# A change to a kernel

A Trainium2 kernel in raw Bass. Each change is traced through the code before it is run; then its result is given, and at the end why.

## The inputs

From the reference program:

~~~python
D_MODEL = 1024
BATCH = 1
SEQ = 512
DEPTH = 2
N_MIXERS = 2
N_NSA_LAYERS = (DEPTH + N_MIXERS - 1) // N_MIXERS
N_DIFF_LAYERS = DEPTH // N_MIXERS
REL_BUCKETS = 32
REL_MAX_DIST = 128
N_BIAS_MAPS = 16
NSA_HEADS = 16
NSA_GROUPS = 4
NSA_HPG = NSA_HEADS // NSA_GROUPS
NSA_HEAD_DIM = D_MODEL // NSA_HEADS
NSA_WIDTH = NSA_HEADS * NSA_HEAD_DIM
NSA_KV = NSA_GROUPS * NSA_HEAD_DIM
CMP_BLOCK = 32
CMP_STRIDE = 16
CMP_HIDDEN = 2 * NSA_HEAD_DIM
SEL_BLOCK = 64
SEL_TOPK = 8
WINDOW = 512
NSA_QBLOCK = 64
NSA_SPLIT_SIZES = [NSA_WIDTH] + [NSA_KV] * 6 + [3 * NSA_HEADS, NSA_WIDTH]
NSA_IN = sum(NSA_SPLIT_SIZES)
DIFF_HEADS = 8
DIFF_HALF = D_MODEL // (2 * DIFF_HEADS)
DIFF_VDIM = 2 * DIFF_HALF
DIFF_WIDTH = DIFF_HEADS * DIFF_VDIM
DIFF_IN = 4 * DIFF_WIDTH
DIFF_QBLOCK = 128
NEG = -1e30
BIG = 1e9
EPS = 1e-6
N_A_LAYERS = DEPTH // 2
N_B_LAYERS = DEPTH - N_A_LAYERS
HEAD_DIM = 64
RWKV_HEADS = D_MODEL // HEAD_DIM
DECAY_LORA = 64
AAA_LORA = 64
GATE_LORA = 160
def setup_inputs(seed=0):
    out = dict(first_inputs(seed))
    for name, value in second_inputs(seed + 1).items():
        if name != "x":
            out[name + "_2"] = value
    return out
def setup_inputs(seed=0):
    import zlib
    import numpy as np
    out = dict(_drawn_inputs(seed))
    spreads = {}
    factors = {'w_decay1_2': 8.0, 'w_decay2_2': 8.0, 'gn_b_2': 5.724, 'sinks_2': 8.0, 'conv_b_2': 5.84}
    for name, (base, spread) in spreads.items():
        noise = np.random.default_rng([zlib.crc32(name.encode()), seed]).standard_normal(out[name].shape)
        drawn = base * np.exp(spread * noise) if base else spread * noise
        out[name] = __import__('jax').numpy.asarray(drawn.astype(out[name].dtype))
    for name, factor in factors.items():
        out[name] = (out[name] * factor).astype(out[name].dtype)
    return out
~~~

## The kernel

This version passes the check below. Parts that the changes do not touch are left out, as marked.

~~~python
from contextlib import ExitStack
import numpy as np
import concourse.bass as bass
from concourse import mybir
ALU = mybir.AluOpType
ACT = mybir.ActivationFunctionType
AX = mybir.AxisListType.X
F32 = mybir.dt.float32
BF16 = mybir.dt.bfloat16
F32R = mybir.dt.float32r
P = 128
T = 512
NT = T // P
# ... lines 14 to 17 left out
HEADS, GROUPS, HPG, DH = 16, 4, 4, 64
# ... lines 19 to 21 left out
NCP = 32
CMP_K = CMP_BLOCK * DH // P
DIFF_HEADS = 8
# ... lines 25 to 30 left out
DECAY_SCALE = float(np.exp(-0.5))
BLK = 32
CH = 64
# ... lines 34 to 43 left out
    for part in range(3):
# ... lines 45 to 50 left out
C_MASKS = C_BAND + 2 * P
# ... lines 52 to 62 left out
    chunk, at = r // CH, r % CH
# ... lines 64 to 67 left out
    for at in (14, 46):
# ... lines 69 to 78 left out
class Env:
    RAW = 3
    PARTS = 3
# ... lines 82 to 89 left out
        self.ps = ctx.enter_context(nc.psum_tensor("ps", [P, 8, 512], F32))
        self.at = 0
# ... lines 92 to 105 left out
        self.stat = self.take(256)
# ... lines 107 to 130 left out
        self.rms_ready = self.sem("rms_ready")
# ... lines 132 to 152 left out
    def take(self, *shape, at=None):
        n = int(np.prod(shape))
        if at is None:
            at = self.at
            self.at += n + -n % 8
        assert at + n <= self.words, (at + n, self.words)
        self.buffers += 1
        v = self.nc.alloc_sbuf_tensor_at(f"buffer{self.buffers}", [P, n], F32, offset=self.arena_base + 4 * at)[:]
        if len(shape) == 2:
            v = v.rearrange("p (a b) -> p a b", a=shape[0])
        if len(shape) == 3:
            v = v.rearrange("p (a b c) -> p a b c", a=shape[0], b=shape[1])
        return v
    def take_r(self, name, a, b, at=None):
# ... lines 167 to 195 left out
        k, n, part = self.loads[ld][1:4]
# ... lines 197 to 204 left out
        src, k, n, _, _ = self.loads[ld]
# ... lines 206 to 257 left out
def project_features(env, pe, ld, rhs, g, cols=P, ready=None, tokens=slice(0, T), bank=None, between=None, lows=None):
# ... lines 259 to 278 left out
        mm = nc.tensor.matmul(out, lo[:, k, :], rhs[0][:, k, tokens], start=False, stop=(k == KD - 1))
# ... lines 280 to 282 left out
def project_tokens(env, pe, lds, lhs, g, kd=KD, elsewhere=0, turns=None, ready=None, ending=None, low_banks=None, places=(4, 5, 6, 7), free=None):
# ... lines 284 to 297 left out
    def lows(index, i, last=NT - 1):
# ... lines 299 to 308 left out
    def both(index, i, last=NT - 1):
        env.wait_lo(pe, lds[index])
        highs(index, i)
        lows(index, i, last)
    if g > elsewhere:
        pe.wait_ge(env.proj_taken, g - elsewhere)
    first, apart = 0, len(lds) - env.PARTS if banks == 2 else len(lds)
    if turns:
        first = 3
# ... lines 318 to 320 left out
        for index, i in ((0, 0), (0, 1), (0, 2), (1, 0), (1, 1), (1, 2), (2, 0),
                         (0, 3), (1, 3), (2, 1), (2, 2), (2, 3)):
# ... lines 323 to 331 left out
        first = 3
        for index in range(first):
# ... lines 334 to 337 left out
        for index in range(first):
            both(index, 0, 1)
            both(index, 1, 1)
    for index in range(first, apart):
# ... lines 342 to 356 left out
        for index, i in ((a, 0), (b, 0), (a, 1), (c, 0), (b, 1), (c, 1), (a, 2), (b, 2), (c, 2), (a, 3), (b, 3), (c, 3)):
# ... lines 358 to 360 left out
def load_tokens(env, w, c0, n, kd=KD):
# ... lines 362 to 370 left out
def load_features(env, w, c0, n, cols=P):
# ... lines 372 to 381 left out
        self.env = env
# ... lines 383 to 393 left out
        self.bias = env.take(HEADS, T, at=env.words - HEADS * T)
        at = env.area + KD * T + 2 * GROUPS * T
# ... lines 396 to 411 left out
        env, io, nc = self.env, self.env.io, self.env.nc
        for i, end in enumerate((1, 2, NT)):
# ... lines 414 to 420 left out
        for part in range(3):
# ... lines 422 to 441 left out
        env, nc = self.env, self.env.nc
# ... lines 443 to 449 left out
        env, nc = self.env, self.env.nc
# ... lines 451 to 473 left out
        for part in range(3):
# ... lines 475 to 478 left out
        env, nc = self.env, self.env.nc
# ... lines 480 to 487 left out
        env, nc = self.env, self.env.nc
# ... lines 489 to 495 left out
class Renorm:
    def __init__(self, env, g_row, u):
        self.env, self.g_row, self.u = env, g_row, u
# ... lines 499 to 507 left out
        env = self.env
        if self.g_row is not None:
            pool.dma_start(env.next_g, self.g_row.partition_broadcast(P)).then_inc(env.next_g_arrived, 16)
    def square(self, act, step, i):
        env, nc = self.env, self.env.nc
        step(nc.scalar.activation(env.uT[:, :, i * P:(i + 1) * P], env.x[:, i, :].rearrange("p (k t) -> p k t", t=P),
                                  ACT.Square, accum_out=self.ssq[:, i:i + 1]))
        nc.scalar.activation(self.rms[:, i:i + 1], self.ssq[:, i:i + 1], ACT.Sqrt, scale=1.0 / D,
                             bias=env.eps).then_inc(env.rms_ready, 1)
    def gain(self, dve, i):
        env, nc = self.env, self.env.nc
# ... lines 519 to 522 left out
        env, nc = self.env, self.env.nc
# ... lines 524 to 530 left out
    def unit(self, act, i):
        act.wait_ge(self.env.rstd_ready, self.n + i + 1)
        self.env.nc.scalar.activation(self.un[:, i, :], (self.env.x if self.g_row is None else self.un)[:, i, :], ACT.Copy,
                                      scale=self.rstd[:, i:i + 1]).then_inc(self.env.un_ready, 1)
    def turn(self, pe, i):
        env, nc = self.env, self.env.nc
# ... lines 537 to 544 left out
        env, nc = self.env, self.env.nc
# ... lines 546 to 548 left out
    def low(self, dve, i):
        env, nc = self.env, self.env.nc
# ... lines 551 to 559 left out
class Norm(Stage):
    def __init__(self, env, g_row, u, setup):
        super().__init__(env)
        self.norm, self.setup = Renorm(env, g_row, u), setup
# ... lines 564 to 567 left out
    def scalar(self, act, step):
        env, norm = self.env, self.norm
        act.wait_ge(self.setup.rows_zeroed, 1)
        env.nc.scalar.activation(env.sqrt_junk, env.eps, ACT.Sqrt)
        def square(i):
            act.wait_ge(self.setup.x_arrived[min(i, 2)], 16)
            norm.square(act, step, i)
# ... lines 575 to 595 left out
class Output(Stage):
    def __init__(self, env, w_out, g_row, oT, o=None, z=None, kd=KD, following=None, before=None, rows=None):
# ... lines 598 to 600 left out
        self.before = before
# ... lines 602 to 613 left out
        self.norm = Renorm(env, *following) if following else None
# ... lines 615 to 624 left out
        env, nc = self.env, self.env.nc
# ... lines 626 to 639 left out
        env = self.env
# ... lines 641 to 650 left out
        project_tokens(env, pe, self.lds, self.oT, self.g0, self.kd, elsewhere=elsewhere, turns=turns, ready=ready,
                       ending=ending, low_banks=low_banks)
# ... lines 653 to 669 left out
    def scalar(self, act, step):
        env, nc = self.env, self.env.nc
# ... lines 672 to 682 left out
        def square(i):
            act.wait_ge(env.proj_ready, self.g0 + 2 * i + 2)
            step(nc.scalar.activation(self.y[:, i, :].rearrange("p (b n) -> p b n", b=2),
                                      env.ps[:, 2 * i:2 * i + 2, :], ACT.Square, accum_out=self.ssq[:, i:i + 1]))
            nc.scalar.activation(self.rms[:, i:i + 1], self.ssq[:, i:i + 1], ACT.Sqrt, scale=1.0 / D,
                                 bias=env.eps).then_inc(env.yrms_ready, 1)
# ... lines 689 to 736 left out
        env = self.env
# ... lines 738 to 756 left out
    def vector(self, dve, step):
        env, nc = self.env, self.env.nc
# ... lines 759 to 771 left out
        def add(i):
# ... lines 773 to 810 left out
    def low(self, dve, k):
        env = self.env
# ... lines 813 to 827 left out
        at = D + 6 * width
# ... lines 829 to 831 left out
        env, nc = self.env, self.env.nc
# ... lines 833 to 844 left out
        project_features(env, pe, ld, u, g, cols=3 * HEADS, bank=self.m.GATE_BANK)
# ... lines 846 to 859 left out
        env, nc, m = self.env, self.env.nc, self.m
# ... lines 861 to 875 left out
        for (keys, (lds, g)), (kT, v) in zip(self.branches, ((m.ksT, m.vs), (m.kwT, m.vw))):
# ... lines 877 to 893 left out
class NsaCompressed(Stage):
# ... lines 895 to 918 left out
        self.s_ready, self.s_taken = env.sem("cs_ready"), env.sem("cs_taken")
        self.shifted, self.p_ready, self.p_scaled = env.sem("c_shifted"), env.sem("cp_ready"), env.sem("cp_scaled")
        self.pT_ready, self.pT_taken = env.sem("cpT_ready"), env.sem("cpT_taken")
        self.o_ready, self.o_taken = env.sem("co_ready"), env.sem("co_taken")
# ... lines 923 to 926 left out
    def tensor(self, pe):
        env, nc, m = self.env, self.env.nc, self.m
# ... lines 929 to 946 left out
        def bias(i):
# ... lines 948 to 963 left out
        _, g_gates = self.gates
# ... lines 965 to 1021 left out
    def scalar(self, act, step):
        env, nc, m = self.env, self.env.nc, self.m
        def split(k):
            env.split_hi(act, self.z[min(k, KD - 1)][0] + max(k - KD + 1, 0))
        def take(k):
            act.wait_ge(env.proj_ready, self.z[k][1] + 1)
            nc.scalar.activation(m.z[:, k, :], env.ps[:, k % 2, :], ACT.Silu).then_inc(env.proj_taken, 1)
# ... lines 1029 to 1038 left out
        nc.scalar.activation(m.hid[:, 0:P], env.ps[:, 6, 0:P], ACT.Silu,
                             bias=m.hid_bias[:, 0:1]).then_inc(self.hid_taken, 1)
# ... lines 1041 to 1044 left out
        nc.scalar.activation(m.hid[:, P:2 * P], env.ps[:, 7, 0:P], ACT.Silu,
                             bias=m.hid_bias[:, 2:3]).then_inc(self.hid_taken, 1)
# ... lines 1047 to 1051 left out
        for i in range(NT):
# ... lines 1053 to 1057 left out
            nc.scalar.activation(m.oT.rearrange("p (k b) t -> p b k t", b=2)[:, :, :, i * P:(i + 1) * P],
                                 env.ps[:, 3:5, :].rearrange("p b (k t) -> p b k t", t=P), ACT.Copy).then_inc(self.o_taken, 1)
    def vector(self, dve, step):
        env, nc, m = self.env, self.env.nc, self.m
        col = lambda n: m.cstat[:, n, :].rearrange("p (s h) -> p s h", s=2)
        heads = lambda x: x.rearrange("p s (h c) -> p s h c", c=NCP)
        wide = lambda c: c.unsqueeze(3).to_broadcast([P, 2, HEADS // 2, NCP])
        pc = heads(m.pc)
        def take(i):
            dve.wait_ge(self.bias_ready, i + 1)
            if i >= 2:
                dve.wait_ge(self.p_ready, i - 1)
            nc.vector.tensor_copy(m.sc[:, i % 2, :, :], env.ps[:, 6, :].rearrange("p (s c) -> p s c", s=2)).then_inc(self.bias_taken, 1)
            dve.wait_ge(self.bias_taken, i + 1)
            dve.wait_ge(self.s_ready, i + 1)
            for odd in range(2):
                part = m.sc[:, i % 2, :, :].rearrange("p s (h two c) -> p s h two c", two=2, c=NCP)[:, :, :, odd, :]
                add = nc.vector.tensor_tensor(part, env.ps[:, 7 - 5 * odd, 0:256].rearrange("p (s h c) -> p s h c", s=2, c=NCP),
                                              part, ALU.add)
            add.then_inc(self.s_taken, 1)
            dve.wait_ge(self.s_taken, i + 1)
# ... lines 1079 to 1098 left out
        for i in range(NT):
# ... lines 1100 to 1105 left out
            dve.wait_ge(self.p_ready, i + 1)
# ... lines 1107 to 1122 left out
        self.s_ready = s(prefix + "scores_ready")
        self.s_biased = s(prefix + "scores_biased")
        self.p_ready = s(prefix + "probs_ready")
        self.pT_ready = s(prefix + "probsT_ready")
        self.pT_copied = s(prefix + "probsT_copied")
        self.pv_done = s(prefix + "pv_done")
        self.o_taken = s(prefix + "o_taken")
class PairAttend(Attend):
    AHEAD = 3
    SLOTS = 4
# ... lines 1133 to 1142 left out
    def slot(self, u, st):
        return 2 * (u % self.SLOTS) + st
    def invert(self, dve, u):
        at = self.slot(u, 0)
        dve.wait_ge(self.p_ready, 2 * u + 2)
        self.env.nc.vector.reciprocal(self.m.scale[:, at:at + 2], self.m.psum[:, at:at + 2]).then_inc(self.inverse_ready, 1)
class NsaAttend(PairAttend):
# ... lines 1150 to 1161 left out
    def wait_banks_free(self, pe):
        pe.wait_ge(self.o_taken, KD)
    def tensor(self, pe):
        env, nc, m = self.env, self.env.nc, self.m
        n_pairs = len(self.pairs)
        halves = [slice(0, 64), slice(64, 128)]
        def scores(u):
            k, i, br = self.pairs[u]
            if u >= 2:
                pe.wait_ge(self.s_biased, 2 * (u - 2) + 2)
            for st, half in enumerate(halves):
                nc.tensor.matmul(self.banks(u)[:, st, 0:P * (i + 1)], m.qT[half, k, i * P:(i + 1) * P],
                                 (m.ksT, m.kwT)[br][half, k // 2, 0:P * (i + 1)],
                                 start=True, stop=True).then_inc(self.s_ready, 1)
# ... lines 1176 to 1185 left out
        def values(u):
# ... lines 1187 to 1189 left out
            if u % self.per == 0 and k >= 2:
                pe.wait_ge(self.o_taken, k - 1)
# ... lines 1192 to 1197 left out
            mm.then_inc(self.pv_done, 1)
        self.compressed.wait_taken(pe)
        for step in range(n_pairs + self.AHEAD + 1):
# ... lines 1201 to 1206 left out
    def scalar(self, act, step):
        env, nc, m = self.env, self.env.nc, self.m
        n_pairs = len(self.pairs)
        def exp(u, st):
            n, at = P * (self.pairs[u][1] + 1), self.slot(u, st)
            act.wait_ge(self.s_biased, 2 * u + st + 1)
            nc.scalar.activation(m.p[:, at, 0:n], m.p[:, at, 0:n], ACT.Exp, scale=-1.0, bias=m.nmax[:, at:at + 1],
                                 accum_out=m.psum[:, at:at + 1]).then_inc(self.p_ready, 1)
        def copy(u):
            n = P * (self.pairs[u][1] + 1)
            act.wait_ge(self.pT_ready, 2 * u + 2)
            if u >= 2:
                act.wait_ge(self.pv_done, u - 1)
            nc.scalar.activation(m.pT[u % 2][:, 1, 0:n], env.ps[:, 5, 0:n], ACT.Copy).then_inc(self.act_copied, 1)
# ... lines 1221 to 1239 left out
    def gpsimd(self, pool, step):
        nc, m = self.env.nc, self.m
        def scale(u):
# ... lines 1243 to 1250 left out
        def gated(k):
            pool.wait_ge(self.o_taken, k + 1)
            o = m.oT[:, k, :]
            nc.gpsimd.tensor_tensor(o, o, m.z[:, k, :], ALU.mult).then_inc(self.o_gated, 1)
        def low(k):
# ... lines 1256 to 1267 left out
    def vector(self, dve, step):
        env, nc, m = self.env, self.env.nc, self.m
        n_pairs = len(self.pairs)
        def bias(u, st):
            k, i, br = self.pairs[u]
            n, at = P * (i + 1), self.slot(u, st)
            dve.wait_ge(self.s_ready, 2 * u + st + 1)
            if u >= self.SLOTS:
                dve.wait_ge(self.pT_ready, 2 * (u - self.SLOTS) + st + 1)
            nc.vector.tensor_tensor_reduce(m.p[:, at, 0:n], self.banks(u)[:, st, 0:n],
                                           m.bias[:, 2 * k + st, T - n:T], -1.0, 1e38, ALU.add, ALU.min,
                                           m.nmax[:, at:at + 1]).then_inc(self.s_biased, 1)
        def copy(u):
            n = P * (self.pairs[u][1] + 1)
            dve.wait_ge(self.pT_ready, 2 * u + 1)
            if u >= 2:
                dve.wait_ge(self.pv_done, u - 1)
            nc.vector.tensor_copy(m.pT[u % 2][:, 0, 0:n], env.ps[:, 4, 0:n]).then_inc(self.pT_copied, 1)
        def take(k):
            dve.wait_ge(self.pv_done, self.per * (k + 1))
            o = m.oT[:, k, :]
            nc.vector.tensor_tensor(o, env.ps[:, 6 + k % 2, :], o, ALU.add).then_inc(self.o_taken, 1)
        for u in range(n_pairs + self.AHEAD):
            if u < n_pairs:
                bias(u, 0)
            if u >= self.AHEAD:
                copy(u - self.AHEAD)
            if u < n_pairs:
                bias(u, 1)
# ... lines 1297 to 1303 left out
        dve.wait_ge(self.o_taken, KD)
# ... lines 1305 to 1308 left out
class NsaMemory:
    STRIPS_LATE = 6
    GATE_BANK = 2
    def __init__(self, env, bias, setup):
        at = env.area
        def take(*shape):
            nonlocal at
            v = env.take(*shape, at=at)
            at += int(np.prod(shape))
            return v
        self.bias = bias
        self.hot, self.table3 = setup.hot, setup.table3
        self.qT = take(KD, T)
        self.ksT, self.kwT = take(GROUPS, T), take(GROUPS, T)
# ... lines 1323 to 1327 left out
        at = lo_at
        self.u = [env.take_r("nsa_u_hi", KD, T, at=env.uT_at), env.take_r("nsa_u_lo", KD, T, at=lo_at)]
        strips = bias[:, :, 0:2 * P]
# ... lines 1331 to 1333 left out
        self.kcmp = strips[:, 12, 0:GROUPS * NCP].rearrange("p (g c) -> p g c", c=NCP)
        self.hid = strips[:, 13, :]
        self.p = take(8, 512)
        self.pT = [env.take(2, 512, at=env.post_g_at), env.take(2, 512, at=env.pair_at)]
        assert at <= lo_at + KD * T
        small = Area(env, env.post_g_at)
        self.w2 = small(192)
        self.pe_rows = small(2, P)
        self.hid_bias = small(4)
        assert small.at <= env.post_g_at + D
        self.small_arrived = env.sem("small_arrived")
        small = Area(env, env.small_at)
        self.gate = small(NT, 3 * HEADS)
        self.cstat = small(3, HEADS)
        small = Area(env, env.stat_at + 64)
        self.nmax, self.psum, self.scale = small(8), small(8), small(8)
# ... lines 1350 to 1356 left out
    def __init__(self, env, at=None):
        self.env, self.at = env, env.area if at is None else at
# ... lines 1359 to 1363 left out
class DiffMemory:
    def __init__(self, env, bias):
        take = Area(env)
        self.bias = bias
        self.qT, self.kT, self.v = take(KD, T), take(KD, T), take(NT, D)
        self.u = [env.take_r("diff_u_hi", KD, T, at=env.uT_at), env.take_r("diff_u_lo", KD, T, at=take.at)]
        self.oT = [env.take_r("diff_o_hi", KD, T, at=env.area), env.take_r("diff_o_lo", KD, T, at=env.area + KD * T)]
        self.z = env.big.rearrange("p (k t) -> p k t", k=KD)
        self.p, self.pT = take(8, 512), take(2, 512)
        self.sq = take(2, 512)
        assert take.at <= env.words - HEADS * T, take.at
# ... lines 1375 to 1381 stand in the diff
    def __init__(self, env, m, attend):
        super().__init__(env)
        self.m, self.attend = m, attend
        w = env.io["diff_w_in"][0]
        self.k = load_features(env, w, D, D)
        self.z = load_features(env, w, 3 * D, D)
        self.v = load_tokens(env, w, 2 * D, D)
        self.q = load_features(env, w, 0, D)
# ... lines 1390 to 1396 left out
    def gpsimd(self, pool, step):
        for n, name in enumerate(("q1", "k1", "q2", "k2")):
# ... lines 1399 to 1401 left out
    def tensor(self, pe):
        env, u = self.env, self.m.u
# ... lines 1404 to 1412 left out
        for j, (ld, g) in enumerate(self.q):
            env.wait_bank(pe, g)
            project_features(env, pe, ld, u, g, bank=self.q_bank(j), between=first_scores if j == KD - 1 else None)
    def scalar(self, act, step):
        env, nc, m = self.env, self.env.nc, self.m
        env.split_hi(act, self.k[0][0])
        for j, (ld, g) in enumerate(self.k):
            env.split_hi(act, ld + 1)
            act.wait_ge(env.proj_ready, g + 1)
            nc.scalar.activation(m.kT[:, j, :], env.bank(g), ACT.Copy).then_inc(env.proj_taken, 1)
        for k, (ld, g) in enumerate(self.z):
            env.split_hi(act, ld + 1)
            act.wait_ge(env.proj_ready, g + 1)
            nc.scalar.activation(m.z[:, k, :], env.bank(g), ACT.Silu).then_inc(env.proj_taken, 1)
        act.wait_ge(self.dots_ready, 1)
        nc.scalar.activation(m.exps, m.dots, ACT.Exp).then_inc(self.exps_ready, 1)
# ... lines 1429 to 1434 left out
        for j, (ld, g) in enumerate(self.q):
            env.split_hi(act, min(ld + 1, self.q[-1][0]))
            act.wait_ge(env.proj_ready, g + 1)
            nc.scalar.activation(m.qT[:, j, :], env.ps[:, self.q_bank(j), :], ACT.Copy,
                                 scale=DH ** -0.5).then_inc(env.proj_taken, 1)
    def vector(self, dve, step):
        nc, m = self.env.nc, self.m
        dve.wait_ge(self.lq_arrived, 64)
        step(nc.vector.tensor_tensor_reduce(m.lprod, m.lq[:, 0, :], m.lq[:, 1, :], 1.0, 0.0, ALU.mult, ALU.add,
                                            m.dots[:, 0:1]))
        nc.vector.tensor_tensor_reduce(m.lprod, m.lq[:, 2, :], m.lq[:, 3, :], 1.0, 0.0, ALU.mult, ALU.add,
                                       m.dots[:, 1:2]).then_inc(self.dots_ready, 1)
        _, g = self.z[0]
        for k in range(KD):
            dve.wait_ge(self.env.proj_taken, g + k + 1)
            nc.vector.tensor_scalar(m.z[:, k, :], m.z[:, k, :], self.env.vec[:, V_SUBLN + k:V_SUBLN + k + 1], None,
                                    ALU.mult)
        dve.wait_ge(self.exps_ready, 1)
        step(nc.vector.tensor_tensor(m.lam, m.exps[:, 1:2], m.exps[:, 0:1], ALU.subtract))
        step(nc.vector.tensor_scalar(m.lam, m.lam, -LAMBDA_INIT, None, ALU.add))
# ... lines 1455 to 1463 stand in the diff
        s = env.sem
        self.ratio_ready, self.scaled, self.a_ready = s("diff_ratio_ready"), s("diff_second_scaled"), s("diff_combined")
# ... lines 1466 to 1472 stand in the diff
        pe.wait_ge(self.normed, 4 if k < 4 else 8)
    def slot(self, u):
# ... lines 1475 to 1509 stand in the diff
                self.scores(pe, step)
            if step == self.AHEAD:
                pe.wait_ge(env.proj_taken, self.queries + 1)
            if 0 <= step - self.AHEAD < n_units:
                turn(step - self.AHEAD)
            if step - self.AHEAD - 1 >= 0:
                values(step - self.AHEAD - 1)
    def scalar(self, act, step):
# ... lines 1518 to 1531 stand in the diff
            nc.scalar.activation(m.pT[:, u % 2, 0:n], env.ps[:, 4 + u % 2, 0:n], ACT.Copy).then_inc(self.pT_copied, 1)
        def square(b):
            act.wait_ge(self.o_taken, b + 1)
            if b >= 2:
                act.wait_ge(self.ms_ready, b - 1)
            nc.scalar.activation(m.sq[:, b % 2, :], self.four(b), ACT.Square).then_inc(self.squared, 1)
        def root(lot):
            first, end = self.LOTS[lot]
            act.wait_ge(self.ms_ready, end)
            nc.scalar.activation(m.nrstd[:, first:end, :], m.nstat[:, first:end, :], ACT.Sqrt).then_inc(self.rms_ready, 1)
        for u in range(n_units + self.AHEAD):
            if u in self.SPLITS:
                env.split_hi(act, self.ahead - 1 + self.SPLITS.index(u))
            if u < n_units:
# ... lines 1546 to 1588 stand in the diff
        def mean_square(b):
            dve.wait_ge(self.squared, b + 1)
            stat = m.nstat[:, b, :]
            step(nc.vector.tensor_reduce(stat, heads(m.sq[:, b % 2, :]), AX, ALU.add))
# ... lines 1593 to 1599 stand in the diff
        for u in range(n_units + self.AHEAD):
            if u < n_units:
# ... lines 1602 to 1631 stand in the diff
        super().__init__(env)
        self.layer, self.m = layer, m
        w = env.io["w_up_2"][layer]
        self.lds = []
        self.g0 = env.groups
        for j in range(FT):
            for half in range(2):
                self.lds += [ld for ld, _ in load_features(env, w, half * D_FF + j * P, P)]
        self.scaled, self.gelu_done, self.product_ready, self.act_hi_ready, self.act_done = m.signals
# ... lines 1641 to 1646 left out
    def tensor(self, pe):
        env, nc = self.env, self.env.nc
        for n, ld in enumerate(self.lds):
            project_features(env, pe, ld, self.m.u, self.g0 + n, tokens=LATE if n < 3 else slice(0, T))
    def col(self, which, half, j):
        at = V_CONV + 176 * self.layer + 44 * which + FT * half + j
# ... lines 1653 to 1655 left out
    def scalar(self, act, step):
        env, nc, m = self.env, self.env.nc, self.m
# ... lines 1658 to 1666 left out
        for j in range(FT):
            for half in range(2):
# ... lines 1669 to 1674 left out
                nc.scalar.activation(m.conv[:, 2 * (j % 2) + half, :], env.bank(g), ACT.Identity,
                                     scale=self.col(2, half, j), bias=self.col(3, half, j)).then_inc(self.scaled, 1)
# ... lines 1677 to 1684 left out
    def vector(self, dve, step):
        env, nc, m = self.env, self.env.nc, self.m
# ... lines 1687 to 1695 left out
        for j in range(FT):
            for half in range(2):
                g = self.g0 + 2 * j + half
                c = m.conv[:, 2 * (j % 2) + half, :]
                dve.wait_ge(self.scaled, 2 * (self.tiles_before + j) + half + 1)
                step(nc.vector.scalar_tensor_tensor(c[:, 1:T], env.bank(g)[:, 0:T - 1], self.col(1, half, j), c[:, 1:T],
                                                    ALU.mult, ALU.add))
                nc.vector.scalar_tensor_tensor(c[:, 2:T], env.bank(g)[:, 0:T - 2], self.col(0, half, j), c[:, 2:T],
                                               ALU.mult, ALU.add).then_inc(env.proj_taken, 1)
# ... lines 1705 to 1713 left out
        at = env.area
# ... lines 1715 to 1717 left out
        take = Area(env, env.big_at)
        self.conv, self.gelu = take(4, 512), take(2, 512)
        self.signals = [env.sem(name) for name in ("up_scaled", "gelu_done", "product_ready", "act_hi_ready", "act_done")]
class SwaMemory:
    def __init__(self, env):
        take = Area(env)
        lo_at = env.area + 2 * FT * T
        self.u = [env.take_r("swa_u_hi", KD, T, at=env.uT_at), env.take_r("swa_u_lo", KD, T, at=lo_at)]
        self.kT, self.v = take(GROUPS, T), take(NT, 256)
        self.q = take(KD, T)
        self.p, self.pT = take(8, 264), take(2, 2, 256)
        self.sinks, self.nsinks = take(HEADS), take(HEADS)
        self.nmax, self.psum, self.scale = take(8), take(8), take(8)
# ... lines 1731 to 1737 left out
        for ld, _ in self.keys:
# ... lines 1739 to 1743 left out
        env = self.env
        for ld, g in self.keys:
            project_features(env, pe, ld, self.m.u, g, tokens=LATE)
        project_tokens(env, pe, self.values[0], self.m.u, self.values[1], elsewhere=len(self.keys))
# ... lines 1748 to 1752 left out
        env, nc, m = self.env, self.env.nc, self.m
# ... lines 1754 to 1767 left out
class SwaProject(Stage):
# ... lines 1769 to 1772 left out
        for ld, _ in self.q:
# ... lines 1774 to 1784 left out
        env = self.env
# ... lines 1786 to 1792 left out
    def scalar(self, act, step):
        env, nc = self.env, self.env.nc
        env.split_hi(act, self.q[0][0])
        for j, (ld, g) in enumerate(self.q):
# ... lines 1797 to 1802 left out
            nc.scalar.activation(self.m.q[:, j, :], env.ps[:, self.q_bank(j), :], ACT.Copy,
                                 scale=DH ** -0.5).then_inc(env.proj_taken, 1)
# ... lines 1805 to 1810 left out
class SwaAttend(PairAttend):
# ... lines 1812 to 1829 left out
    def scores(self, pe, u):
        nc, m = self.env.nc, self.m
        k, i = self.pairs[u]
        if u >= 2:
            pe.wait_ge(self.s_biased, 2 * (u - 2) + 2)
        for st, half in enumerate(self.HALVES):
            nc.tensor.matmul(self.banks(u)[:, st, 0:self.width(u)], m.q[half, k, i * P:(i + 1) * P],
                             m.kT[half, k // 2, P * (i + 1) - self.width(u):P * (i + 1)],
                             start=True, stop=True).then_inc(self.s_ready, 1)
    def exp(self, act, u, st):
        nc, m = self.env.nc, self.m
        n, at = self.width(u) + 1, self.slot(u, st)
        act.wait_ge(self.s_biased, 2 * u + st + 1)
        act.wait_ge(self.sink_put, u + 1)
        nc.scalar.activation(m.p[:, at, 0:n], m.p[:, at, 0:n], ACT.Exp, scale=-1.0, bias=m.nmax[:, at:at + 1],
                             accum_out=m.psum[:, at:at + 1]).then_inc(self.p_ready, 1)
    def tensor(self, pe):
        env, nc, m = self.env, self.env.nc, self.m
# ... lines 1848 to 1857 left out
        def values(u):
# ... lines 1859 to 1869 left out
            mm.then_inc(self.pv_done, 1)
        for step in range(n_pairs + self.AHEAD + 1):
# ... lines 1872 to 1879 left out
    def pT(self, u):
# ... lines 1881 to 1883 left out
    def scalar(self, act, step):
        env, nc, m = self.env, self.env.nc, self.m
        n_pairs = len(self.pairs)
        def copy(u):
            act.wait_ge(self.pT_ready, u + 1)
            if u >= 2:
                act.wait_ge(self.pv_done, u - 1)
            dst, src = self.pT(u)
            nc.scalar.activation(dst, src, ACT.Copy).then_inc(self.act_copied, 1)
        def high(k):
            act.wait_ge(self.pv_done, self.per * (k + 1))
# ... lines 1895 to 1906 left out
    def gpsimd(self, pool, step):
        nc, m = self.env.nc, self.m
        n_pairs = len(self.pairs)
        one = self.env.const[:, C_MASKS + CH - 1:C_MASKS + CH]
        def sink(u):
            k, n, at = self.pairs[u][0], self.width(u), self.slot(u, 0)
            if u >= self.SLOTS:
                pool.wait_ge(self.pT_ready, u - self.SLOTS + 1)
            nc.gpsimd.tensor_copy(m.p[:, at:at + 2, n], m.nsinks[:, 2 * k:2 * k + 2]).then_inc(self.sink_put, 1)
        def scale(u):
            pool.wait_ge(self.inverse_ready, u + 1)
            for st in range(2):
                at = self.slot(u, st)
                p = m.p[:, at, 0:self.width(u)]
                nc.gpsimd.tensor_scalar(p, p, m.scale[:, at:at + 1], one, ALU.mult, ALU.mult).then_inc(self.p_scaled, 1)
# ... lines 1922 to 1928 left out
    def vector(self, dve, step):
# ... lines 1930 to 1932 left out
        def bias(u, st):
            n, at, h = self.width(u), self.slot(u, st), 2 * self.pairs[u][0] + st
            dve.wait_ge(self.s_ready, 2 * u + st + 1)
            if u >= self.SLOTS:
                dve.wait_ge(self.pT_ready, u - self.SLOTS + 1)
            nc.vector.tensor_tensor_reduce(m.p[:, at, 0:n], self.banks(u)[:, st, 0:n], band[:, 2 * P - n:2 * P],
                                           -1.0, m.nsinks[:, h:h + 1], ALU.add, ALU.min,
                                           m.nmax[:, at:at + 1]).then_inc(self.s_biased, 1)
        def copy(u):
            dve.wait_ge(self.pT_ready, u + 1)
            if u >= 2:
                dve.wait_ge(self.pv_done, u - 1)
            dst, src = self.pT(u)
            nc.vector.tensor_copy(dst, src).then_inc(self.pT_copied, 1)
        def low(k):
# ... lines 1948 to 1962 left out
class RwkvMemory:
    def __init__(self, env):
        slot = lambda n: env.area + n * KD * T
# ... lines 1966 to 2009 left out
        first = env.take(32, BLK, at=slot(6))
# ... lines 2011 to 2024 left out
class RwkvProject(Stage):
# ... lines 2026 to 2030 left out
    V_PLACES = [(2, 3, 0, 1), (4, 5, 6, 7)]
# ... lines 2032 to 2107 left out
    def tensor(self, pe):
# ... lines 2109 to 2149 left out
        def second(k):
            if k >= 2:
                pe.wait_ge(env.proj_taken, self.second_group(k - 2, 1) + 1)
            cols = slice(k * P, (k + 1) * P)
# ... lines 2154 to 2233 left out
        for half, (lds, g) in enumerate(self.v):
            project_tokens(env, pe, lds, m.mixes[self.V], g, elsewhere=2 + 4 * half, ready=None if half else ready,
                           places=self.V_PLACES[half], free=free(half))
# ... lines 2237 to 2245 left out
    def vector(self, dve, step):
# ... lines 2247 to 2255 left out
        def low(n, k):
# ... lines 2257 to 2344 left out
    def scalar(self, act, step):
# ... lines 2346 to 2353 left out
        def take(entry, dst, func, rows=P):
            g = entry[1]
            act.wait_ge(env.proj_ready, g + 1)
            nc.scalar.activation(dst, env.bank(g)[0:rows, :], func).then_inc(env.proj_taken, 1)
        def square(k):
            if k >= 2:
                act.wait_ge(self.ss_ready, k - 1)
            nc.scalar.activation(m.kk_squares[k % 2], m.k[:, k, :], ACT.Square, scale=col(2, k)).then_inc(self.sq_ready, 1)
# ... lines 2362 to 2390 left out
        def second(k):
            for which, dst in enumerate((m.decay, m.a)):
                g = self.second_group(k, which)
                act.wait_ge(env.proj_ready, g + 1)
                nc.scalar.activation(dst[:, k, :], env.ps[:, 2 * (k % 2) + which, :], ACT.Sigmoid,
                                     bias=col(which, k)).then_inc(env.proj_taken, 1)
# ... lines 2397 to 2422 left out
        for k, (ld, g) in enumerate(self.r):
            if k:
                act.wait_ge(self.weight_taken, k)
            nc.scalar.activation(env.ps[:, self.WEIGHT, :], m.a[:, k, :], ACT.Identity, scale=col(3, k),
                                 bias=m.keep[:, k:k + 1]).then_inc(self.weight_ready, 1)
# ... lines 2428 to 2433 left out
            nc.scalar.activation(env.ps[:, self.SHRINK, :], m.decay[:, k, :], ACT.Exp,
                                 scale=-DECAY_SCALE).then_inc(self.shrink_ready, 1)
# ... lines 2436 to 2674 left out
        def square(n):
            self.wait_taken(act, "T", n)
            if n >= 2:
                act.wait_ge(self.var_ready, n - 1)
            c, _, _, ks = self.place(n)
            nc.scalar.activation(m.squares[:, n % 2, :].rearrange("p (k f) -> p k f", f=P), m.o[:, c, ks, :],
                                 ACT.Square).then_inc(self.squared, 1)
# ... lines 2682 to 3025 left out
~~~

## The check

Each version is built for the chip and then run in the instruction-level simulator with its race detector on. The run must end, and the outputs must be finite and agree with the reference within bounds. A version can fail by a data race, a semaphore race, a deadlock, NaN or inf, wrong values, a read of memory that it has not written, or a refusal by the build. The simulator fills memory that was never written with NaN and refuses most reads of bytes that still belong to an earlier tile. The race detector takes semaphore waits and drains, with what follows from them, as order. Queue order serves between TensorE's matmuls and transposes, except in the row-tile case below; on another engine it does not order a compute instruction's write after an earlier compute instruction's read, whatever the distance. It also counts as data races, when nothing orders them, two engines on one PSUM bank and 32-partition quadrant, reads included; two matmuls from different row tiles of one tiling mode into one bank and quadrant; and two Pool instructions in which different Q7 cores both read or both write the same 16 partitions, the cores being counted from each operand's start partition. A wait on an engine's compute instruction covers its earlier compute instructions. Most reads of SBUF or PSUM bytes last written under another tensor's name are refused, padding included.

## Change 1, to the kernel above

~~~diff
--- before.py
+++ after.py
@@ -1375,7 +1375,7 @@
         self.o = env.uT.rearrange("p k t -> p (k t)").rearrange("p (t d) -> p t d", t=NT)
         small = Area(env, env.small_at)
         self.dots, self.exps, self.lam = small(2), small(2), small(1)
-        self.nmax, self.psum, self.inv, self.ratio = small(8), small(8), small(16), small(4)
+        self.nmax, self.psum, self.inv, self.ratio = small(32), small(32), small(16), small(16)
         self.nstat, self.nrstd = small(8, 4), small(8, 4)
         self.lq, self.lprod = env.lambda_work[:, 0:4 * DH].rearrange("p (a b) -> p a b", a=4), env.lambda_work[:, 4 * DH:5 * DH]
 class DiffProject(Stage):
@@ -1455,9 +1455,10 @@
 class DiffAttend(Attend):
     AHEAD = 3
     SLOTS = 4
-    SPLITS = [12, 22]
-    LOTS = [(0, 6), (6, 7), (7, 8)]
-    NORMS = [0, 2, 4, 6, 1, 3, 5, 7]
+    SPLITS = [8, 15]
+    LOTS = [(0, 5), (5, 7), (7, 8)]
+    GROUPS = [(i, half) for half in range(2) for i in reversed(range(NT))]
+    TOGETHER = [4, 2, 1, 1]
     def __init__(self, env, m):
         super().__init__(env, "diff_")
         self.m = m
@@ -1466,7 +1467,27 @@
         self.squared, self.ms_ready, self.rms_ready = s("diff_squared"), s("diff_ms_ready"), s("diff_rms_ready")
         self.normed = s("diff_normed")
         self.tensor_goes_on = self.scalar_goes_on = self.vector_goes_on = self.gpsimd_goes_on = True
-        self.units = [(i, h) for i in reversed(range(NT)) for h in range(DIFF_HEADS)]
+        self.units, self.ends = [], []
+        for b, (i, half) in enumerate(self.GROUPS):
+            n = self.TOGETHER[i]
+            self.units += [(b, i, range(h, h + n)) for h in range(4 * half, 4 * half + 4, n)]
+            self.ends.append(len(self.units) - 1)
+    def places(self, u):
+        b, i, heads = self.units[u]
+        n = P * (i + 1)
+        for part, h in enumerate(heads):
+            yield part, h, slice(part * n, part * n + n)
+    def total(self, u):
+        return P * (self.units[u][1] + 1) * len(self.units[u][2])
+    def stat(self, x, u, part, mp):
+        at = 8 * (u % self.SLOTS) + 2 * part + mp
+        return x[:, at:at + 1]
+    def both(self, x, u):
+        at = 8 * (u % self.SLOTS)
+        return x[:, at:at + 2 * len(self.units[u][2])]
+    def ratios(self, u):
+        at = 4 * (u % self.SLOTS)
+        return self.m.ratio[:, at:at + len(self.units[u][2])]
     def wait_rows(self, pe, k):
         if k < 2:
             pe.wait_ge(self.o_taken, 7 + k)
@@ -1475,35 +1496,36 @@
         return 2 * (u % self.SLOTS)
     def scores(self, pe, u):
         env, nc, m = self.env, self.env.nc, self.m
-        i, h = self.units[u]
+        i = self.units[u][1]
         if u >= 2:
             pe.wait_ge(self.s_biased, 2 * (u - 1))
-        for mp in range(2):
-            q = slice(64 * mp, 64 * mp + 64)
-            nc.tensor.matmul(env.ps[:, 2 * (u % 2) + mp, 0:P * (i + 1)], m.qT[q, h, i * P:(i + 1) * P],
-                             m.kT[q, h, 0:P * (i + 1)], start=True, stop=True).then_inc(self.s_ready, 1)
+        for _, h, cols in self.places(u):
+            for mp in range(2):
+                q = slice(64 * mp, 64 * mp + 64)
+                mm = nc.tensor.matmul(env.ps[:, 2 * (u % 2) + mp, cols], m.qT[q, h, i * P:(i + 1) * P],
+                                      m.kT[q, h, 0:P * (i + 1)], start=True, stop=True)
+        mm.then_inc(self.s_ready, 1)
     def tensor(self, pe):
         env, nc, m = self.env, self.env.nc, self.m
         n_units = len(self.units)
         def turn(u):
-            i = self.units[u][0]
             pe.wait_ge(self.a_ready, u + 1)
             if u >= 2:
                 pe.wait_ge(self.pT_copied, u - 1)
-            for kt in range(i + 1):
+            for kt in range(self.total(u) // P):
                 tr = nc.tensor.transpose(env.ps[:, 4 + u % 2, kt * P:(kt + 1) * P],
                                          m.p[:, self.slot(u), kt * P:(kt + 1) * P], env.ident)
             tr.then_inc(self.pT_ready, 1)
         def values(u):
-            i, h = self.units[u]
-            b = u // 4
+            b, i, _ = self.units[u]
             pe.wait_ge(self.pT_copied, u + 1)
-            if u % 4 == 0 and b >= 2:
+            if b >= 2 and u == self.ends[b - 1] + 1:
                 pe.wait_ge(self.o_taken, b - 1)
-            for kt in range(i + 1):
-                mm = nc.tensor.matmul(env.ps[:, 6 + b % 2, (u % 4) * P:(u % 4 + 1) * P],
-                                      m.pT[:, u % 2, kt * P:(kt + 1) * P], m.v[:, kt, h * P:(h + 1) * P],
-                                      start=(kt == 0), stop=(kt == i))
+            for _, h, cols in self.places(u):
+                for kt in range(i + 1):
+                    at = cols.start + kt * P
+                    mm = nc.tensor.matmul(env.ps[:, 6 + b % 2, (h % 4) * P:(h % 4 + 1) * P], m.pT[:, u % 2, at:at + P],
+                                          m.v[:, kt, h * P:(h + 1) * P], start=(kt == 0), stop=(kt == i))
             mm.then_inc(self.pv_done, 1)
         for step in range(n_units + self.AHEAD + 1):
             if 2 <= step < n_units:
@@ -1518,14 +1540,15 @@
         env, nc, m = self.env, self.env.nc, self.m
         n_units = len(self.units)
         def exps(u):
-            n = P * (self.units[u][0] + 1)
             for mp in range(2):
                 act.wait_ge(self.s_biased, 2 * u + mp + 1)
-                at = self.slot(u) + mp
-                nc.scalar.activation(m.p[:, at, 0:n], m.p[:, at, 0:n], ACT.Exp, scale=-1.0, bias=m.nmax[:, at:at + 1],
-                                     accum_out=m.psum[:, at:at + 1]).then_inc(self.p_ready, 1)
+                for part, _, cols in self.places(u):
+                    p = m.p[:, self.slot(u) + mp, cols]
+                    ex = nc.scalar.activation(p, p, ACT.Exp, scale=-1.0, bias=self.stat(m.nmax, u, part, mp),
+                                              accum_out=self.stat(m.psum, u, part, mp))
+                ex.then_inc(self.p_ready, 1)
         def copy(u):
-            n = P * (self.units[u][0] + 1)
+            n = self.total(u)
             act.wait_ge(self.pT_ready, u + 1)
             if u >= 2:
                 act.wait_ge(self.pv_done, u - 1)
@@ -1546,43 +1569,47 @@
                 exps(u)
             if u >= self.AHEAD:
                 copy(u - self.AHEAD)
-            if u % 4 == 1 and u > 8:
-                square(u // 4 - 2)
+            if u - 6 in self.ends:
+                square(self.ends.index(u - 6))
             if u == n_units:
                 root(0)
+        square(6)
+        square(7)
         root(1)
-        square(7)
         root(2)
     def four(self, b):
-        return self.m.o[:, self.units[4 * b][0], 512 * (b % 2):512 * (b % 2) + 512]
+        i, half = self.GROUPS[b]
+        return self.m.o[:, i, 512 * half:512 * half + 512]
     def vector(self, dve, step):
         env, nc, m = self.env, self.env.nc, self.m
         n_units = len(self.units)
         c2 = (1.0 - LAMBDA_INIT) ** 2
         heads = lambda x: x.rearrange("p (h d) -> p h d", d=P)
         def bias(u):
-            i, h = self.units[u]
+            i = self.units[u][1]
             n = P * (i + 1)
             if u >= self.SLOTS:
                 dve.wait_ge(self.pT_ready, u - self.SLOTS + 1)
+            dve.wait_ge(self.s_ready, u + 1)
             for mp in range(2):
-                bank, at = 2 * (u % 2) + mp, self.slot(u) + mp
-                dve.wait_ge(self.s_ready, 2 * u + mp + 1)
-                nc.vector.tensor_tensor_reduce(m.p[:, at, 0:n], env.ps[:, bank, 0:n], m.bias[:, 2 * h + mp, T - n:T],
-                                               -1.0, 1e38, ALU.add, ALU.min,
-                                               m.nmax[:, at:at + 1]).then_inc(self.s_biased, 1)
+                for part, h, cols in self.places(u):
+                    low = nc.vector.tensor_tensor_reduce(m.p[:, self.slot(u) + mp, cols], env.ps[:, 2 * (u % 2) + mp, cols],
+                                                         m.bias[:, 2 * h + mp, T - n:T], -1.0, 1e38, ALU.add, ALU.min,
+                                                         self.stat(m.nmax, u, part, mp))
+                low.then_inc(self.s_biased, 1)
         def invert(u):
-            at = self.slot(u)
+            b, _, heads_of = self.units[u]
             dve.wait_ge(self.p_ready, 2 * u + 2)
-            inv = 2 * (u % 8)
-            if u >= 8:
-                dve.wait_ge(self.o_taken, u // 4 - 1)
-            step(nc.vector.reciprocal(m.inv[:, inv:inv + 2], m.psum[:, at:at + 2]))
-            ratio = m.ratio[:, u % self.SLOTS:u % self.SLOTS + 1]
-            nc.vector.tensor_scalar(ratio, m.inv[:, inv + 1:inv + 2], m.lam, m.psum[:, at:at + 1], ALU.mult,
-                                    ALU.mult).then_inc(self.ratio_ready, 1)
+            if b >= 2:
+                dve.wait_ge(self.o_taken, b - 1)
+            first = 8 * (b % 2) + 2 * (heads_of[0] % 4)
+            inv, psum = m.inv[:, first:first + 2 * len(heads_of)], self.both(m.psum, u)
+            step(nc.vector.reciprocal(inv, psum))
+            maps = lambda x, mp: x.rearrange("p (h two) -> p two h", two=2)[:, mp]
+            nc.vector.scalar_tensor_tensor(self.ratios(u), maps(inv, 1), m.lam, maps(psum, 0), ALU.mult,
+                                           ALU.mult).then_inc(self.ratio_ready, 1)
         def take(b):
-            dve.wait_ge(self.pv_done, 4 * b + 4)
+            dve.wait_ge(self.pv_done, self.ends[b] + 1)
             inv = m.inv[:, 8 * (b % 2):8 * (b % 2) + 8].rearrange("p (u two) -> p u two", two=2)[:, :, 0:1]
             nc.vector.tensor_tensor(heads(self.four(b)), heads(env.ps[:, 6 + b % 2, :]), inv.to_broadcast([P, 4, P]),
                                     ALU.mult).then_inc(self.o_taken, 1)
@@ -1593,7 +1620,7 @@
             step(nc.vector.tensor_scalar(stat, stat, 1.0 / (P * c2), EPS / c2, ALU.mult, ALU.add))
             nc.vector.reciprocal(stat, stat).then_inc(self.ms_ready, 1)
         def norm(b):
-            dve.wait_ge(self.rms_ready, 1 + max(b - 5, 0))
+            dve.wait_ge(self.rms_ready, 1 + [first <= b < end for first, end in self.LOTS].index(True))
             o = heads(self.four(b))
             nc.vector.tensor_tensor(o, o, m.nrstd[:, b, :].unsqueeze(2).to_broadcast([P, 4, P]),
                                     ALU.mult).then_inc(self.normed, 1)
@@ -1602,30 +1629,35 @@
                 bias(u)
             if 1 <= u <= n_units:
                 invert(u - 1)
-            if u % 4 == 0 and u >= 8:
-                take(u // 4 - 2)
-            if u % 4 == 2 and u > 8:
-                mean_square(u // 4 - 2)
+            if u - 5 in self.ends:
+                take(self.ends.index(u - 5))
+            if u - 7 in self.ends:
+                mean_square(self.ends.index(u - 7))
             if u > n_units:
-                norm(self.NORMS[u - n_units - 1])
-        norm(4)
+                norm(u - n_units - 1)
+        take(6)
+        mean_square(5)
+        norm(2)
         take(7)
-        norm(6)
+        norm(3)
+        mean_square(6)
         mean_square(7)
-        for b in self.NORMS[4:]:
+        for b in range(4, 8):
             norm(b)
     def gpsimd(self, pool, step):
         nc, m = self.env.nc, self.m
         one = self.env.const[:, C_MASKS + CH - 1:C_MASKS + CH]
-        for u, (i, h) in enumerate(self.units):
-            n, at = P * (i + 1), self.slot(u)
-            first, second, ratio = m.p[:, at, 0:n], m.p[:, at + 1, 0:n], m.ratio[:, u % self.SLOTS:u % self.SLOTS + 1]
+        for u in range(len(self.units)):
+            at, n = self.slot(u), self.total(u)
             if u in self.SPLITS:
                 self.env.split_lo(pool, self.ahead - 1 + self.SPLITS.index(u))
             pool.wait_ge(self.ratio_ready, u + 1)
-            nc.gpsimd.tensor_scalar(second, second, ratio, one, ALU.mult, ALU.mult).then_inc(self.scaled, 1)
+            for part, _, cols in self.places(u):
+                second = m.p[:, at + 1, cols]
+                ts = nc.gpsimd.tensor_scalar(second, second, self.ratios(u)[:, part:part + 1], one, ALU.mult, ALU.mult)
+            ts.then_inc(self.scaled, 1)
             pool.wait_ge(self.scaled, u + 1)
-            nc.gpsimd.tensor_tensor(first, first, second, ALU.add).then_inc(self.a_ready, 1)
+            nc.gpsimd.tensor_tensor(m.p[:, at, 0:n], m.p[:, at, 0:n], m.p[:, at + 1, 0:n], ALU.add).then_inc(self.a_ready, 1)
 class FfnUp(Stage):
     IN_LOW_BANKS = True
     def __init__(self, env, layer, m):
~~~

### Trace

1. Hunks in order.
- DiffMemory: `nmax`, `psum` grow from 8 to 32 words and `ratio` from 4 to 16, in the area at `env.small_at`.
- Constants: `SPLITS`, `LOTS`, new `GROUPS` and `TOGETHER`; `NORMS` is removed.
- `units`, `ends` and the helpers `places`, `total`, `stat`, `both`, `ratios`.
- `scores`: several heads per unit into banks 0-3; one `s_ready` increment per unit.
- `turn`, `values`: banks 4-5 and 6-7; changed `o_taken` wait.
- `exps`, `copy`, the square/root schedule and `four`.
- `bias`, `invert` (now `scalar_tensor_tensor`), `take`, `norm` and the VectorE schedule.
- `gpsimd`: one scale per part; `scaled`, `a_ready`.

2. Units. GROUPS are b0=(3,0), b1=(2,0), b2=(1,0), b3=(0,0), and b4..b7 the same with half 1. TOGETHER gives 4, 4, 2, 1 units per group, so n_units=22 and ends=[3,7,9,10,14,18,20,21]. Totals are 512 (i=3), 384, 2×256=512 and 4×128=512, so each fits a bank. `stat` reaches 24+6+1=31 (<32). `ratios` reaches 15 (<16). `inv` reaches 8+8=16. The small area grows by 56 words; its limit is in left-out lines.

3. Scores, counts. `bias(u)` waits `s_ready ≥ u+1`, which matches one increment per unit. `s_biased` and `p_ready` stay at two per unit. `scores(u)` waits `s_biased ≥ 2(u-1)`, meaning both biases of unit u-2, the last readers of those banks. The mp=0 and mp=1 row tiles write different banks, and each bank sees one row tile only. Does the last matmul's increment (row tile 64, bank+1) cover the mp=0 matmuls? The check says a wait on an engine's compute instruction covers its earlier compute instructions, and the Trainium skill, TensorE: Matmul & The Clock Gate, states that matmuls complete in program order. Each part is a start-and-stop group, so clearing bits loses nothing.

4. `values`. Heads of a group accumulate one after another into columns `(h%4)*P`; each head's chain closes before the next `start=True`. The first unit of group b waits `o_taken ≥ b-1`, that is take(b-2), the reader of the same bank 6+b%2. `take(b)` waits `pv_done ≥ ends[b]+1`. PE writing the other bank meanwhile does not collide. take(b-1) on bank 6+(b-1)%2 is ordered against values of group b+1 by that group's wait.

5. VectorE schedule. The loop runs u=0..24. take fires at u=8,12,14,15,19,23 for b=0..5, and take(6), take(7) follow the loop. mean_square fires at u=10,14,16,17,21 for b=0..4; b=5 would need u=25 and sits in the tail. norm(0) is at u=23 and norm(1) at u=24. ScalarE squares fire at u=9,13,15,16,20,24 for b=0..5; root(0) is at u=22.

6. Can `invert` wait on a take that stands later in its own queue? invert(v) is issued at u=v+1, before that trip's take, and waits `o_taken ≥ b-1`, needing take(b-2).
- v=8 (b2), u=9: needs take(0) from u=8. Met.
- v=10 (b3), u=11: needs `o_taken ≥ 2`, which is take(1). take(1) is issued when `u - 5 in self.ends` with ends[1]=7, so at u=12.

At u=11 only take(0) has been issued, so `o_taken` is at most 1. VectorE alone increments `o_taken` in this stage, in `take`.

7. Cross-check of step 6 against the passing code. There invert(v) with v≥8 waited `v//4 - 1`. For v=8, at u=9, the value was 1, from take(0) at u=8. For v=12, at u=13, the value was 2, from take(1) at u=12. So the semaphore starts at 0 and counts takes, which confirms the reading. `o_taken` is made per stage, as `s(prefix + "o_taken")`.

Unit indices recounted: b0 holds units 0-3, b1 4-7, b2 (i=1, TOGETHER[1]=2) `range(0,4,2)` units 8-9, and b3 (i=0, 4 together) unit 10. So invert(10) has b=3 and waits `o_taken ≥ 2` at u=11, while `take(1)` stands one trip later on the same sequencer. The order inside trip u=11 is bias(11), invert(10), then the test `6 in ends`, which is false. VectorE blocks for ever at that wait.

Lines 1600-1601 `for u in range(n_units + self.AHEAD): if u < n_units:` are printed, and the rest of the loop body is in the diff, so no hidden take exists.

8. Further instances of the same wait.
- v=11 (b4), u=12: needs `o_taken ≥ 3`, take(2) at u=14. Also unmet.
- v=15 (b5), u=16: needs 4, take(3) at u=15. Met.
- v=19 (b6), u=20: needs 5, take(4) at u=19. Met.
- v=21 (b7), u=22: needs 6, take(5) at u=23. Unmet.

The first block is at u=11.

9. What follows from the block. GpSimd waits `ratio_ready ≥ 11`, PE's turn(10) waits `a_ready ≥ 11`, and ScalarE's copy(10) waits `pT_ready ≥ 11`. None can be met, so all engines stop.

10. Faults before the block. Are there races among units 0-11?
- `nmax` slot reuse: bias(u) waits `pT_ready ≥ u-3`, which follows turn(u-4), a_ready, ratio_ready and the exps of u-4. Ordered.
- `psum` rewrite by exps(u) follows bias(u), which follows invert(u-4) by the same chain.
- `ratios` rewrite by invert(u) follows that chain through the GpSimd scale of u-4.
- `inv` for b2 follows take(0) by the wait.
- The reciprocal is wrapped in `step` before `scalar_tensor_tensor` reads `inv`.
- Consecutive per-part instructions touch disjoint columns, and all GpSimd operands start at partition 0.
- `maps(inv,1)` and `maps(psum,0)` are [P, heads] strided SBUF views with the same start partition as `m.lam`, which is legal. (inv1·lam)·psum0 equals the old formula.

11. The enlarged small area. `lam`, `dots` and `exps` come first and do not move. `nmax`, `psum` and `ratio` are each written before they are read, under their own names. `nstat` and `nrstd` move up 56 words; whether they overlap a neighbour depends on left-out lines, and `nstat` is first written at mean_square(0), u=10. `wait_rows` still expects the old `normed` order, but it lies after the block.

12. Weighing. The self-wait in invert(10) on `o_taken ≥ 2`, with take(1) issued one trip later on VectorE, is certain on every schedule. An overlap of the small area or a refusal by the build could come earlier, but no printed line shows one. The forecast is a deadlock.

Verdict before the run: it deadlocks (chance of passing: 3 in 100).

### Result

The version deadlocked.

~~~text
DeadlockException: Deadlock detected!
simulate(): machine quiescent with 23 timeline(s) still parked — deadlock:
  core 0 I-14637: parked on SemWait { wait: SyncWait { sync_type: semaphore, id: 201, ant_name: Some("diff_scores_biased"), wait_mode: sem_ge_imm, wait_value: Some(25), wait_reg: None }, receive_overhead_ns: 8 }
  core 0 I-17974: parked on SemWait { wait: SyncWait { sync_type: semaphore, id: 206, ant_name: Some("diff_o_taken"), wait_mode: sem_ge_imm, wait_value: Some(2), wait_reg: None }, receive_overhead_ns: 7 }
  core 0 I-20709: parked on SemWait { wait: SyncWait { sync_type: semaphore, id: 207, ant_name: Some("diff_ratio_ready"), wait_mode: sem_ge_imm, wait_value: Some(11), wait_reg: None }, receive_overhead_ns: 35 }
[cut]
~~~

## Trying a fix

Steps 6 to 8 found it. `diff_o_taken` 2 is `invert(10)`, `diff_ratio_ready` 11 is GpSimd's unit 10, and `diff_scores_biased` 25 is `exps(12)`, awaiting `bias(12)`. Four group slots in `inv` let each invert wait only for take(b-4), issued earlier; hoisting takes would disturb the schedule.

~~~diff
--- before.py
+++ after.py
@@ -1376,5 +1376,5 @@
         small = Area(env, env.small_at)
         self.dots, self.exps, self.lam = small(2), small(2), small(1)
-        self.nmax, self.psum, self.inv, self.ratio = small(32), small(32), small(16), small(16)
+        self.nmax, self.psum, self.inv, self.ratio = small(32), small(32), small(32), small(16)
         self.nstat, self.nrstd = small(8, 4), small(8, 4)
         self.lq, self.lprod = env.lambda_work[:, 0:4 * DH].rearrange("p (a b) -> p a b", a=4), env.lambda_work[:, 4 * DH:5 * DH]
@@ -1601,7 +1601,7 @@
             b, _, heads_of = self.units[u]
             dve.wait_ge(self.p_ready, 2 * u + 2)
-            if b >= 2:
-                dve.wait_ge(self.o_taken, b - 1)
-            first = 8 * (b % 2) + 2 * (heads_of[0] % 4)
+            if b >= 4:
+                dve.wait_ge(self.o_taken, b - 3)
+            first = 8 * (b % 4) + 2 * (heads_of[0] % 4)
             inv, psum = m.inv[:, first:first + 2 * len(heads_of)], self.both(m.psum, u)
             step(nc.vector.reciprocal(inv, psum))
@@ -1611,5 +1611,5 @@
         def take(b):
             dve.wait_ge(self.pv_done, self.ends[b] + 1)
-            inv = m.inv[:, 8 * (b % 2):8 * (b % 2) + 8].rearrange("p (u two) -> p u two", two=2)[:, :, 0:1]
+            inv = m.inv[:, 8 * (b % 4):8 * (b % 4) + 8].rearrange("p (u two) -> p u two", two=2)[:, :, 0:1]
             nc.vector.tensor_tensor(heads(self.four(b)), heads(env.ps[:, 6 + b % 2, :]), inv.to_broadcast([P, 4, P]),
                                     ALU.mult).then_inc(self.o_taken, 1)
~~~

Groups 4 to 7 first invert at u=12, 16, 20 and 22, needing takes issued at u=8, 12, 14 and 15, so every self-wait is met and `inv` is never overwritten unread. The recounted takes, squares, roots and tail waits also advance. `inv` needs 16 more words; `NsaMemory` takes at least 240 at the same `env.small_at`, so space likely suffices. Left-out weight splits and output lines remain the risk. Chance of passing: 83 in 100.

The patched version passed the check.

The run confirms that no wait in the schedule blocks and that the wider `inv` fits; it was not run on a chip. The patch cures the fault and keeps the whole change, giving up 16 words. "each invert wait only for take(b-4)" holds for groups 4 to 7; groups 0 to 3 wait for no take. The `NsaMemory` space estimate and the safety of the weight splits leaned on left-out lines.

## Why change 1 failed

The rule comes from the code: an engine cannot get past a wait whose increment it issues later in its own queue. Before the change every group had four units, so the take that an invert needed stood at least one trip earlier. A chip would hang too (not run): the Trainium skill, Debugging Trainium Hangs, names unsatisfiable semaphore waits as a cause.

The trace in hindsight. Step 6 decided it, and step 7 rightly confirmed how `o_taken` counts. Step 9 is false on ScalarE: "ScalarE's copy(10) waits `pT_ready ≥ 11`". copy(10) stands at u=13 and is not reached; ScalarE stops at u=12 in exps(12), waiting for `s_biased ≥ 25`. The later unmet waits of step 8 (units 11 and 21) are removed by the repair. Step 11 rested on left-out lines for the small area; the patched version, which takes 16 words more, passed. Step 11 was wrong to suggest a mismatch in the `normed` order: groups 0 to 3 are now half 0 and are normed first, as groups 0, 2, 4, 6 were under `NORMS`, so `4 if k < 4 else 8` still fits.

To carry over. When a change makes groups of unequal length, list for each wait on a semaphore that the same engine increments the trip of the wait and the trip of the increment, especially for the shortest groups. The increment must be issued first: for example, the ring of slots guarded by that wait is made deep enough, or the instruction that increments is moved ahead of the wait.
